# A change to a kernel

A Trainium2 kernel in Tile for eight cores. Each change is traced through the code before it is run; then its result is given, and at the end why.

## The inputs

From the reference program:

~~~python
D_MODEL = 1024
BATCH = 1
SEQ = 2048
DEPTH = 1
CHUNK = 64
D_MIX = D_MODEL
HEAD_DIM = 64
NORM_EPS = 1e-6
RWKV_WIDTH = D_MIX // 2
RWKV_HEADS = RWKV_WIDTH // HEAD_DIM
DECAY_LORA = 32
ICLR_LORA = 32
GATE_LORA = 96
RWKV_COLS = 3 * RWKV_WIDTH + DECAY_LORA + ICLR_LORA + GATE_LORA
GN_EPS = 64e-5
ATT_WIDTH = D_MIX - RWKV_WIDTH
ATT_Q_HEADS = ATT_WIDTH // HEAD_DIM
ATT_KV_HEADS = 2
ATT_GROUP = ATT_Q_HEADS // ATT_KV_HEADS
WINDOW = 128
WINDOW_CHUNKS = WINDOW // CHUNK
KEY_BAND = WINDOW_CHUNKS * CHUNK
ATT_COLS = (ATT_Q_HEADS + 2 * ATT_KV_HEADS) * HEAD_DIM
IN_COLS = RWKV_COLS + ATT_COLS
REL_BUCKETS = 32
REL_MAX_DIST = 128
NEG_INF = -1e30
N_GROUPS = 4
EXPERTS_PER_GROUP = 8
N_EXPERTS = N_GROUPS * EXPERTS_PER_GROUP
TOP_K = 2
D_EXPERT = D_MODEL // 2
ROW_BLOCK = 128
kernel_name = "hybrid_rwkv7_swa_sink_hmoe_block"
~~~

The reference program's inputs, by name, type and shape, before any split over the cores:

~~~text
x: bfloat16 [1, 2048, 1024]
c: bfloat16 [1, 1024]
ada_w: bfloat16 [1, 1024, 6144]
ada_b: bfloat16 [1, 6144]
norm1_g: bfloat16 [1, 1024]
w_in: bfloat16 [1, 1024, 2464]
rwkv_shift_mix: bfloat16 [1, 1696]
rwkv_w0: bfloat16 [1, 512]
rwkv_w2: bfloat16 [1, 32, 512]
rwkv_a0: bfloat16 [1, 512]
rwkv_a2: bfloat16 [1, 32, 512]
rwkv_g2: bfloat16 [1, 96, 512]
rwkv_k_k: bfloat16 [1, 512]
rwkv_k_a: bfloat16 [1, 512]
rwkv_r_k: bfloat16 [1, 8, 64]
rwkv_ln_w: bfloat16 [1, 512]
rwkv_ln_b: bfloat16 [1, 512]
q_norm_g: bfloat16 [1, 64]
k_norm_g: bfloat16 [1, 64]
attn_sinks: bfloat16 [1, 8]
rel_bias: bfloat16 [32, 8]
w_out: bfloat16 [1, 1024, 1024]
norm2_g: bfloat16 [1, 1024]
router_grp_w: bfloat16 [1, 1024, 4]
router_grp_b: bfloat16 [1, 4]
router_exp_w: bfloat16 [1, 1024, 32]
router_exp_b: bfloat16 [1, 32]
exp_w1: bfloat16 [1, 32, 1024, 512]
exp_w3: bfloat16 [1, 32, 1024, 512]
exp_w2: bfloat16 [1, 32, 512, 1024]
~~~

## The kernel

This version passes the check below. Parts that the changes do not touch are left out, as marked.

~~~python
import numpy as np
import ml_dtypes
import concourse.bass as bass
from concourse import mybir
from concourse.replica_groups import get_cc_xor_peer_info
from concourse.kernels.custom_comms.mesh import (
    tile_mesh_allgather_device,
    tile_mesh_alltoall_device,
)
F32, BF, I32, U32 = mybir.dt.float32, mybir.dt.bfloat16, mybir.dt.int32, mybir.dt.uint32
AF = mybir.ActivationFunctionType
OP = mybir.AluOpType
AX = mybir.AxisListType
GROUPS = [list(range(8))]
SYNC = mybir.DependencyInfo(mybir.DependencyClass.Sync, mybir.DependencyReason.DATA)
POOL_SP = [mybir.EngineType.Pool, mybir.EngineType.SP]
DBG = False
STOP = 99
LN20 = float(np.log(2.0**20))
C0 = float(0.5 * np.exp(-0.5))
NBLK = 39
NSTA = 4
NUNC = 14
NEG = -1e30
def input_shard_spec():
    ax = ("core_a", "core_b", "hbm")
    return {"ada_w": (None, None, ax), "ada_b": (None, ax)}
def _bucket(rel):
    half, exact = 16, 8
    b = np.where(rel > 0, half, 0)
    n = np.abs(rel)
    nf = np.maximum(n, 1).astype(np.float32)
    import math
    large = exact + (np.log(nf / np.float32(exact)) / np.float32(math.log(128 / exact)) * np.float32(half - exact)).astype(np.int32)
    large = np.minimum(large, half - 1)
    return b + np.where(n < exact, n, large)
def _consts():
# ... lines 38 to 51 left out
    iota = np.tile(np.arange(128)[None], (128, 1))
# ... lines 53 to 60 left out
def kernel(tc, ins, outs):
    nc = tc.nc
    PE, V, S, G = nc.tensor, nc.vector, nc.scalar, nc.gpsimd
    out = outs[0]
    pid = nc.partition_id()
    def T(pool, shape, dt, name, **kw):
        return pool.tile(list(shape), dt, name=name, tag=kw.pop("tag", name), **kw)
    def dump(name, ap, shape, dt):
        if DBG:
            d = nc.dram_tensor("dbg_" + name, list(shape), dt)
            nc.sync.dma_start(d[:], ap)
# ... lines 72 to 76 left out
    evc = [0]
    def evac(o, i):
        evc[0] += 1
        if evc[0] % 2:
            V.tensor_copy(o, i)
        else:
            S.copy(o, i)
    def mm(o, l, r, start, stop, **kw):
        PE.matmul(o, lhsT=l, rhs=r, start=start, stop=stop, **kw)
    from contextlib import ExitStack
    with ExitStack() as st:
        per = st.enter_context(tc.tile_pool(name="per", bufs=1))
        ap_ = st.enter_context(tc.tile_pool(name="ap", bufs=2, space=bass.MemoryType.PSUM))
        yps = [None]
        pps = [tc.alloc_tile_pool(name="pp", bufs=6, space=bass.MemoryType.PSUM)]
        def PS(name, dt=F32, alt=False, yb=False):
            if yb:
                return yps[0].tile([128, 512], dt, name=name, tag="yb")
            return (ap_ if alt else pps[0]).tile([128, 512 if dt == F32 else 1024], dt, name=name, tag="alt" if alt else "mm")
        cbf = T(per, [128, cbf_np.shape[1]], BF, "cbf")
        cf = T(per, [128, cf_np.shape[1]], F32, "cf")
        iotab = T(per, [128, 128], BF, "iotab")
# ... lines 99 to 114 left out
        iota = cf[:, 192:320]
# ... lines 116 to 122 left out
        tmp_pool = st.enter_context(tc.tile_pool(name="tmp", bufs=2))
        mix = tc.alloc_tile_pool(name="mix", bufs=1)
        wop = tc.alloc_tile_pool(name="wop", bufs=1, side="right")
        w_out = T(wop, [128, 8, 1024], BF, "w_out")
        stB = tc.alloc_tile_pool(name="stB", bufs=1, side="right")
        wkP = tc.alloc_tile_pool(name="wkP", bufs=1)
        stQ = tc.alloc_tile_pool(name="stQ", bufs=1)
        st1 = tc.alloc_tile_pool(name="st1", bufs=1)
# ... lines 131 to 248 left out
        dense = nc.dram_tensor("dense", [2560 * 1024], BF)
# ... lines 250 to 276 left out
        st1 = tc.alloc_tile_pool(name="st1b", bufs=1, reuse_waits="tile")
# ... lines 278 to 298 left out
        mhalf = mh1
        def project(cols, tok, name):
            ps = PS(name)
            m = cols.stop - cols.start
            n = tok.stop - tok.start
            for k in range(8):
                mm(ps[0:m, 0:n], w_in[:, k, cols], hT[:, k, tok], k == 0, k == 7)
            return ps
        def shift(ps, m, col, o):
            t_ = tmp_pool.tile([128, 256], F32, name="sh", tag="sh")
            S.activation(t_[0:m], ps[0:m, 0:256], AF.Copy, scale=pc[0:m, col:col + 1])
            V.scalar_tensor_tensor(o, ps[0:m, 1:257], pomm[0:m, col:col + 1], t_[0:m], OP.mult, OP.add)
# ... lines 311 to 380 left out
        AR = T(wkP, [128, 4, 2, 2, 128], BF, "AR")
# ... lines 382 to 413 left out
        AKV = T(wkP, [128, 2, 8, 2, 64], BF, "AKV")
        Vt = T(wkP, [128, 2, 8, 64], BF, "Vt")
        def ttok(src, dst):
            ps = PS("ptt", BF)
            for j in range(2):
                for i in range(4):
                    PE.transpose(ps[:, (j * 4 + i) * 128:(j * 4 + i + 1) * 128], src(i, j), idb)
            pv = ps[:].rearrange("p (j h n) -> p j h n", j=2, h=8)
            for j in range(2):
                evac(dst(j), pv[:, j])
# ... lines 424 to 428 left out
        wk = tc.alloc_tile_pool(name="wk", bufs=1, reuse_waits="tile")
        X = T(wk, [128, 16, 4, 128], BF, "X")
        for u in range(16):
# ... lines 432 to 444 left out
            else:
                V.scalar_tensor_tensor(x01, ps[:, 0:256], iv, mask4[:, 0:256], OP.mult, OP.mult)
                V.tensor_mul(x23, ps[:, 256:512], mask4[:, 0:256])
        pn = PS("pnk", alt=True)
        mm(pn[:, 0:320], bones, ksq[:], True, True)
        G.tensor_copy(ki[:, 0:1], X[:, 14, 0, 0:1])
# ... lines 451 to 460 left out
        mcol = T(stB, [128, 32], F32, "mcol")
        for q, col in enumerate((modT[:, 16:24], G2c[:], modT[:, 24:32], modT[:, 40:48])):
            V.tensor_copy(mcol[:, q * 8:q * 8 + 8], col)
        ps = PS("pmr", alt=True)
        PE.transpose(ps[0:32, 0:128], mcol[:], idf)
        mrow = T(stB, [32, 128], F32, "mrow")
        V.tensor_copy(mrow[:], ps[0:32, 0:128])
        rows_d = nc.dram_tensor("rows_d", [4, 1024], F32)
# ... lines 469 to 472 left out
        V.tensor_copy(wrf[:], wr[:])
        V.tensor_mul(wrg[:], wrf[:], G2c[:].unsqueeze(2).broadcast_to([128, 8, 36]))
        ps = PS("prc", alt=True)
        for k in range(8):
            PE.matmul(ps[:, 0:36], lhsT=modT[:, 24 + k:25 + k].broadcast_to([128, 128]), rhs=wrf[:, k],
                      start=(k == 0), stop=(k == 7))
        V.tensor_tensor(rcst[:], ps[:, 0:36], rb[:], OP.add)
        scr = nc.dram_tensor("relscr", [4, 128 * 191], BF)
        bsb = T(stQ, [128, 4, 191], BF, "bsb", tag="ksq")
        for i in range(4):
            pr = PS("prel", alt=True)
            rl = T(stQ, [32, 2, 64], BF, "rl%d" % i, tag="rl")
            V.tensor_copy(rl[:], relb[:, 2 * i:2 * i + 2].unsqueeze(2).broadcast_to([32, 2, 64]))
            mm(pr[:, 0:191], rl[:].rearrange("p a b -> p (a b)"), oh[:], True, True)
            evac(bsb[:, i], pr[:, 0:191])
# ... lines 488 to 498 left out
        TT = T(wk, [128, 16, 128], BF, "TT")
        P1 = T(wk, [128, 16, 128], BF, "P1")
        def b4(ap):
            return ap.unsqueeze(1).broadcast_to([128, 4, 128])
        for q in range(4):
            us = slice(4 * q, 4 * q + 4)
# ... lines 505 to 510 left out
        for l in range(1, 6):
            bb = 2 ** l
            def half(ap, w):
                return ap.rearrange("p u (k w b) -> p (u k) w b", w=2, b=bb)[:, :, w, :]
            for q in range(4):
                us = slice(4 * q, 4 * q + 4)
                Nm = T(wk, [128, 4, 128], BF, "Nm%d" % q, bufs=2)
                (V if l < 3 else G).tensor_tensor(Nm[:], X[:, us, 0], b4(lvl[l]), OP.mult)
                ps = PS("pl1")
                for u in range(4):
                    mm(ps[:, u * 128:(u + 1) * 128], Nm[:, u], Tm[:, 4 * q + u], True, True)
                S.copy(P1[:, us], ps[:].rearrange("p (u t) -> p u t", u=4))
            for q in range(4):
# ... lines 524 to 534 left out
                V.tensor_add(half(TT[:, us], 1), ps2[:, 0:256].rearrange("p (k b) -> p k b", b=bb), half(TT[:, us], 1))
        G.tensor_copy(khat[:, :, 0:1], TT[:, 15, 126:128].unsqueeze(2))
        for g in range(2):
            for hh in range(2):
                G.tensor_tensor(khat[hh * 64:hh * 64 + 64, g], kaf[g * 64:g * 64 + 64], ki[g * 64:g * 64 + 64], OP.mult)
        pps[0].release()
        yp = tc.alloc_tile_pool(name="yp", bufs=1, space=bass.MemoryType.PSUM, reuse_waits="tile")
        pps[0] = tc.alloc_tile_pool(name="pp2", bufs=4, space=bass.MemoryType.PSUM, reuse_waits="tile")
# ... lines 543 to 549 left out
        V.tensor_tensor(Bk[:].rearrange("p j h n -> p (j h) n"), ps[:].rearrange("p (u n) -> p u n", n=64),
                        inv[:].unsqueeze(2).broadcast_to([128, 16, 64]), OP.mult)
        ttok(lambda i, j: Kh[:, i, 2 * j:2 * j + 2].rearrange("p c t -> p (c t)"), lambda j: Kk[:, j])
        for j in range(2):
# ... lines 554 to 557 left out
        WU = T(wkP, [128, 2, 8, 2, 64], BF, "WU")
# ... lines 559 to 567 left out
        G.tensor_tensor(Dc[:], Pe[:, :, :, 64:65].broadcast_to([128, 4, 4, 64]),
                        idc.unsqueeze(1).unsqueeze(1).broadcast_to([128, 4, 4, 64]), OP.mult)
        Mbd = T(mix, [128, 4, 4, 128], BF, "Mbd")
        NM = T(mix, [128, 4, 4, 64], BF, "NM")
# ... lines 572 to 587 left out
        for c in range(4):
            nxt = T(wkP, [128, 4, 192], BF, "cmb%d" % (c % 2), tag=("Bh", "Kh")[c % 2])
            for i2 in range(2):
                ps = PS("pcm")
                for a in range(2):
# ... lines 593 to 596 left out
                    elif c < 3:
                        mm(ps[:, o_:o_ + 192], Mbd[:, c, i], cur[:, i], True, True)
                    else:
                        mm(ps[:, o_:o_ + 64], Mbd[:, c, i], cur[:, i, 0:64], True, True)
                        mm(ps[:, o_ + 64:o_ + 192], cur[:, i, 64:192], Mbd[:, c, i], True, True)
                pv = ps[:, 0:384].rearrange("p (a n) -> p a n", a=2)
                dst = mine if c == 3 else nxt
                ii = slice(2 * i2, 2 * i2 + 2)
                if c == 0:
                    V.tensor_copy(dst[:, ii, 0:64], NM[:, 0, ii])
                else:
                    V.tensor_add(dst[:, ii, 0:64], pv[:, :, 0:64], NM[:, c, ii])
                S.copy(dst[:, ii, 64:192], pv[:, :, 64:192])
# ... lines 610 to 613 left out
        for i in range(4):
            ps = PS("pq", alt=True)
            for k in range(8):
                mm(ps[:, 0:256], w_in[:, k, 1696 + i * 128:1824 + i * 128], hT[:, k, 64:320], k == 0, False)
# ... lines 618 to 624 left out
        qrs = T(stQ, [128, 16], F32, "qrs")
        pn = PS("pnq", alt=True)
        for i in range(4):
            for c in range(4):
# ... lines 629 to 633 left out
        Vb = T(stQ, [128, 4, 128], BF, "Vb")
        ps = PS("pva", alt=True)
        for c in range(4):
            for k in range(8):
# ... lines 638 to 640 left out
        p2 = tc.alloc_tile_pool(name="p2", bufs=1, side="right", reuse_waits="tile")
        w2p = tc.alloc_tile_pool(name="w2p", bufs=1, side="right", reuse_waits="tile")
        w2s = T(w2p, [128, 8, 2, 1024], BF, "w2s")
        at = tc.alloc_tile_pool(name="at", bufs=4, side="right", reuse_waits="tile")
        allm = T(p2, [128, 9, 768], BF, "allm")
        G.memset(allm[:, 0], 0.0)
        tile_mesh_allgather_device(tc, allm[:, 1:9], mine[:].rearrange("p i n -> p (i n)"),
                                   "R p f -> S p R f", replica_groups=GROUPS)
        pr4 = pid // 2
        hcol = (pid % 2) * 256
        V.tensor_copy(w2s[:, :, 0, 0:1], allm[:, 8, 64:72].unsqueeze(2))
        src = ins["exp_w2"][0].rearrange("(m f) d n -> f m d n", f=4)[bass.ds(pr4, 1), :, bass.ds(hcol, 256), :]
        for m_ in range(8):
            nc.sync.dma_start(w2s[:, (m_ % 2) * 4 + m_ // 2], src[:, m_].rearrange("o (k p) n -> p (o k) n", p=128))
        yb = [yp.tile([128, 2, 4, 64], F32, name="yb%d" % p_, tag="yb%d" % p_) for p_ in range(2)]
# ... lines 656 to 674 left out
        for j in range(2):
            G.tensor_tensor(gw[:, j], gate[:, j], lnw[:], OP.mult)
            G.tensor_tensor(gb[:, j].rearrange("p (h n) -> p h n", h=8), Vt[:, j],
                            bon[:, j].unsqueeze(2).broadcast_to([128, 8, 64]), OP.mult)
            G.tensor_tensor(gb[:, j], gb[:, j], lnb[:], OP.add)
            G.tensor_tensor(gb[:, j], gb[:, j], gate[:, j], OP.mult)
# ... lines 681 to 683 left out
        for c in range(4):
            ps = PS("plg", alt=True)
            for i in range(4):
                mm(ps[:, i * 128:(i + 1) * 128], qbd[:, i * 4 + c].rearrange("p a t -> p (a t)"),
                   khat[:, i // 2, c * 64:c * 64 + 128], True, True)
            lg = T(at, [128, 4, 128], F32, "lg")
            for i in range(4):
                V.scalar_tensor_tensor(lg[:, i], ps[:, i * 128:(i + 1) * 128], qrs[:, 4 * i + c:4 * i + c + 1],
                                       biast[:, 0 if c == 0 else 1, i], OP.mult, OP.add)
            mx = T(at, [128, 4], F32, "mx")
            V.tensor_reduce(mx[:], lg[:], AX.X, OP.max)
            V.tensor_tensor(mx[:], mx[:], sinkf[:], OP.max)
            V.tensor_tensor(lg[:], lg[:], mx[:].unsqueeze(2).broadcast_to([128, 4, 128]), OP.subtract)
            S.activation(lg[:], lg[:], AF.Exp)
            es = T(at, [128, 4], F32, "es")
            V.tensor_sub(es[:], sinkf[:], mx[:])
            S.activation(es[:], es[:], AF.Exp)
            lgs.append((lg, es))
        av = allm[:].rearrange("p r (i n) -> p r i n", i=4)
        for r in range(1, 7):
            ps = PS("psc")
# ... lines 705 to 709 left out
        V.tensor_copy(Sl[:, 0].rearrange("p (i n) -> p i n", i=4),
                      allm[:, bass.ds(pidv, 1)].rearrange("p r (i n) -> p (r i) n", i=4)[:, :, 0:64])
        for c in range(3):
            ps = PS("psl")
            for i in range(4):
                mm(ps[:, i * 64:(i + 1) * 64], Mbd[:, c, i], Sl[:, c, i * 64:(i + 1) * 64], True, True)
            V.tensor_add(Sl[:, c + 1].rearrange("p (i n) -> p i n", i=4),
                         ps[:, 0:256].rearrange("p (i n) -> p i n", i=4), NM[:, c])
        for c in range(4):
            lg, es = lgs[c]
            dn = T(at, [128, 4], F32, "dn")
            V.tensor_reduce(dn[:], lg[:], AX.X, OP.add)
            V.tensor_add(dn[:], dn[:], es[:])
            V.reciprocal(dn[:], dn[:])
            pr_ = T(at, [128, 4, 128], BF, "pr_", bufs=2)
            G.tensor_tensor(pr_[:], lg[:], dn[:].unsqueeze(2).broadcast_to([128, 4, 128]), OP.mult)
            pt = PS("ppt", BF, alt=True)
            for i in range(4):
                PE.transpose(pt[:, i * 128:(i + 1) * 128], pr_[:, i], idb)
            prT = T(at, [128, 4, 128], BF, "prT", bufs=2)
            S.copy(prT[:], pt[:, 0:512].rearrange("p (i q) -> p i q", i=4))
            po = PS("po", alt=True)
            for i in range(4):
                for hh in range(2):
                    mm(po[hh * 64:hh * 64 + 64, i * 64:(i + 1) * 64], Vb[:, c, (i // 2) * 64:(i // 2) * 64 + 64],
                       prT[:, i, hh * 64:hh * 64 + 64], True, True)
            S.copy(yT[:, 4:8, c * 64:(c + 1) * 64], po[:, 0:256].rearrange("p (i t) -> p i t", i=4))
        at.release()
        wk.release()
        stQ.release()
        wkP.release()
        w13p = tc.alloc_tile_pool(name="w13p", bufs=1, side="right", reuse_waits="tile")
        lt = tc.alloc_tile_pool(name="lt", bufs=1, reuse_waits="tile")
        yc = T(lt, [128, 2, 4, 2, 64], F32, "yc")
        ysq = T(lt, [128, 2, 4, 2, 64], F32, "ysq", tag="x1T")
        mu = T(lt, [128, 2, 4, 2], F32, "mu")
        vr = T(lt, [128, 2, 4, 2], F32, "vr")
        mu2 = T(lt, [128, 2, 4, 2], F32, "mu2")
        ytok = T(lt, [128, 2, 512], BF, "ytok")
        gt1r = T(lt, [128, 1024], F32, "gt1r")
        G2r = T(lt, [128, 1024], F32, "G2r")
        sh2r = T(lt, [128, 1024], F32, "sh2r")
        for q, row in enumerate((gt1r, G2r, sh2r)):
            nc.sync.dma_start(row[:], rows_d[q:q + 1].broadcast_to([128, 1024]))
        w13 = T(w13p, [128, 8, 8, 2, 256], BF, "w13")
        V.tensor_copy(w13[:, 0:6, 0, :, 0:1], allm[:, 8, 64:76].rearrange("p (m w) -> p m w", w=2).unsqueeze(3))
        def w13_load(e):
            for w_, nm in enumerate(("exp_w1", "exp_w3")):
                src = ins[nm][0].rearrange("(m f) d n -> f m d n", f=4)[bass.ds(pr4, 1), (e % 4) * 2 + e // 4, :, bass.ds(hcol, 256)]
                nc.sync.dma_start(w13[:, e, :, w_, :], src.rearrange("o (k p) n -> p (o k) n", p=128))
        for e in range(6):
            w13_load(e)
        for c in range(4):
            j, t_ = c // 2, slice((c % 2) * 64, (c % 2) * 64 + 64)
            for h in range(8):
                par, i = h % 2, h // 2
                p_ = slice(par * 64, par * 64 + 64)
                mm(yb[par][t_, j, i], RqT[p_, i, j, t_], Sl[p_, c, i * 64:(i + 1) * 64], False, True, skip_group_check=True)
        x1 = T(p2, [128, 2, 1024], F32, "x1", tag="allm")
        for par in range(2):
            S.activation(ysq[:, :, :, par], yb[par][:], AF.Square)
            V.tensor_reduce(mu[:, :, :, par], yb[par][:], AX.X, OP.add)
        S.activation(warm[:], ysq[:, 0, 0, 1, 0:1], AF.Sqrt, scale=0.0, bias=eps6[:])
        V.tensor_scalar(mu[:], mu[:], 1.0 / 64, None, OP.mult)
        V.tensor_tensor(mu2[:], mu[:], mu[:], OP.mult)
        V.tensor_reduce(vr[:], ysq[:], AX.X, OP.add)
        V.scalar_tensor_tensor(vr[:], vr[:], 1.0 / 64, mu2[:], OP.mult, OP.subtract)
        S.activation(vr[:], vr[:], AF.Sqrt, bias=epsg[:])
        V.reciprocal(vr[:], vr[:])
        V.scalar_tensor_tensor(mu2[:], mu[:], -1.0, vr[:], OP.mult, OP.mult)
        for j in range(2):
            for i in range(4):
                for par in range(2):
                    sc, bi = vr[:, j, i, par:par + 1], mu2[:, j, i, par:par + 1]
                    if par:
                        S.activation(yc[:, j, i, par], yb[par][:, j, i], AF.Identity, scale=sc, bias=bi)
                    else:
                        V.tensor_scalar(yc[:, j, i, par], yb[par][:, j, i], sc, bi, OP.mult, OP.add)
        for j in range(2):
            eng = G if j else V
            ycf = yc[:, j].rearrange("p i a n -> p (i a n)")
            eng.tensor_tensor(ycf, ycf, gw[:, j], OP.mult)
            eng.tensor_tensor(ytok[:, j], ycf, gb[:, j], OP.add)
        pop = {}
        for j in range(2):
            for n in range(2):
                pop[j, n] = PS("pop")
                for k in range(4, 8):
                    mm(pop[j, n][:], yT[:, k, j * 128:(j + 1) * 128], w_out[:, k, n * 512:(n + 1) * 512], k == 4, False)
        pt = PS("pyt", BF, alt=True)
        for j in range(2):
            for i in range(4):
# ... lines 802 to 805 left out
        for j in range(2):
            for n in range(2):
# ... lines 808 to 811 left out
                V.tensor_tensor(x1[:, j, ns], ps[:], gt1r[:, ns], OP.mult)
                (V if j else G).tensor_tensor(x1[:, j, ns], x1[:, j, ns], x_own[:, j, ns], OP.add)
        dump("x1", x1[:], [128, 2, 1024], F32)
        x1T = T(lt, [128, 8, 256], F32, "x1T")
# ... lines 816 to 860 left out
        V.tensor_copy(gif[:], gi8[:, :, 0])
        V.tensor_tensor(goh[:], gif[:].unsqueeze(2).broadcast_to([128, 2, 4]),
                        iota[:, 0:4].unsqueeze(1).broadcast_to([128, 2, 4]), OP.is_equal)
        V.tensor_scalar(goh[:], goh[:], 1.0, -NEG, OP.subtract, OP.mult)
        for j in range(2):
            V.tensor_tensor(lgt[:, j, 8:40].rearrange("p (g e) -> p g e", g=4), lgt[:, j, 8:40].rearrange("p (g e) -> p g e", g=4),
                            goh[:, j].unsqueeze(2).broadcast_to([128, 4, 8]), OP.add)
            V.max(e8[:, j], lgt[:, j, 8:40])
            V.max_index(ei8[:, j], e8[:, j], lgt[:, j, 8:40])
        V.tensor_copy(eif[:], ei8[:, :, 0:2])
        V.tensor_tensor(ge_[:], lgt[:, :, 0:4], g8[:, :, 0:1].broadcast_to([128, 2, 4]), OP.subtract)
        S.activation(ge_[:], ge_[:], AF.Exp)
        V.tensor_reduce(gs[:], ge_[:], AX.X, OP.add)
        V.reciprocal(gs[:], gs[:])
        V.tensor_sub(ed[:], e8[:, :, 1], e8[:, :, 0])
        S.activation(ed[:], ed[:], AF.Exp)
        V.tensor_scalar(ww[:, :, 0], ed[:], 1.0, None, OP.add)
        V.reciprocal(ww[:, :, 0], ww[:, :, 0])
        V.tensor_mul(ww[:, :, 0], ww[:, :, 0], gs[:])
        V.tensor_mul(ww[:, :, 1], ww[:, :, 0], ed[:])
        for j in range(2):
            V.tensor_scalar(Gt[:, j], iota[:, 0:32], eif[:, j, 0:1], ww[:, j, 0:1], OP.is_equal, OP.mult)
            V.tensor_scalar(oh2[:, j], iota[:, 0:32], eif[:, j, 1:2], ww[:, j, 1:2], OP.is_equal, OP.mult)
            V.tensor_add(Gt[:, j], Gt[:, j], oh2[:, j])
        for j in range(2):
            G.tensor_tensor(h2b[:, j], xss[j][:], sh2r[:], OP.add)
        dump("Gt", Gt[:], [128, 2, 32], F32)
        dump("h2b", h2b[:], [128, 2, 1024], BF)
        gall = T(p2, [128, 16, 32], F32, "gall")
        tile_mesh_allgather_device(tc, gall[:].rearrange("p (r j) e -> p r (j e)", r=8),
                                   Gt[:].rearrange("p j e -> p (j e)"), "R p f -> S p R f", replica_groups=GROUPS, stream="gate")
        G.tensor_copy(w13[:, 6:8, 0, :, 0:1], gall[:, 0, 0:4].rearrange("p (m w) -> p m w", w=2).unsqueeze(3))
        V.scalar_tensor_tensor(h2b[:, 0, 0:1], gall[:, 0, 0:1], 0.0, h2b[:, 0, 0:1], OP.mult, OP.add)
        h2d = nc.dram_tensor("h2d", [128, 16 * 1024], BF)
        h2d_rows = h2d[:].rearrange("p (t d) -> (p t) d", t=16)
        tile_mesh_allgather_device(tc, h2d[:].rearrange("p (r f) -> p r f", r=8),
                                   h2b[:].rearrange("p j d -> p (j d)"), "R p f -> S p R f", replica_groups=GROUPS)
        for e in range(6, 8):
            w13_load(e)
        lt.release()
        mix.release()
        mo = tc.alloc_tile_pool(name="mo", bufs=1, reuse_waits="tile")
        cmask = T(mo, [128, 8, 16], F32, "cmask")
        G.memset(cmask[:], 1.0)
        G.memset(cmask[:, :, 0:1], 0.0)
        dmp = T(mo, [128, NBLK + 1], F32, "dmp")
        V.tensor_scalar(dmp[:].rearrange("p (a b) -> p a b", b=4), iota[:, 0:4].unsqueeze(1).broadcast_to([128, (NBLK + 1) // 4, 4]),
                        128.0, dumpc[:], OP.mult, OP.add)
        dmp = dmp[:, 0:NBLK]
        thr = T(mo, [128, 16], F32, "thr")
        V.tensor_scalar(thr[:], iota[:, 0:16], 128.0, 64.0, OP.mult, OP.add)
        sbase = T(mo, [128, 8], F32, "sbase")
        G.tensor_scalar(sbase[:], iota[:, 0:8], 64.0, 128.0, OP.mult, OP.add)
        send = T(mo, [128, 8], F32, "send")
        G.tensor_scalar(send[:], iota[:, 0:8], 64.0, 192.0, OP.mult, OP.add)
        sdel = T(mo, [128, 8], F32, "sdel")
        G.tensor_scalar(sdel[:], iota[:, 0:8], -64.0, 448.0, OP.mult, OP.add)
        gsel = T(mo, [128, 16, 8], F32, "gsel")
        V.tensor_copy(gsel[:].rearrange("p t (s g) -> p t g s", s=2),
                      gall[:, :, bass.ds(pidv // 2, 8, step=4)].rearrange("p t (g s) -> p t g s", s=2))
        hm = T(mo, [128, 16, 8], BF, "hm")
        V.tensor_scalar(hm[:], gsel[:], 0.0, None, OP.is_gt)
        psx = PS("pcnt")
        hmf = hm[:].rearrange("p t m -> p (t m)")
        mm(psx[:, 128:256], aones, hmf, True, True)
        mm(psx[:, 0:128], triu, hmf, True, True)
        tot = T(mo, [128, 8, 16], F32, "tot")
        cum = T(mo, [128, 8, 16], F32, "cum")
        V.tensor_copy(tot[:], psx[:, 128:256].rearrange("p (t m) -> p m t", m=8))
        V.tensor_tensor_scan(cum[:].rearrange("p m t -> p (m t)"), cmask[:].rearrange("p m t -> p (m t)"),
                             tot[:].rearrange("p m t -> p (m t)"), 0.0, OP.mult, OP.add)
        cmp_ = T(mo, [128, 8, 16], F32, "cmp_")
        nbm = T(mo, [128, 8], F32, "nbm")
        V.tensor_tensor(cmp_[:], cum[:, :, 15:16].broadcast_to([128, 8, 16]),
                        thr[:].unsqueeze(1).broadcast_to([128, 8, 16]), OP.is_gt)
        V.tensor_reduce(nbm[:], cmp_[:], AX.X, OP.add)
        V.tensor_scalar(nbm[:, 3:5], nbm[:, 3:5], 1.0, None, OP.max)
        cnb = T(mo, [128, 8], F32, "cnb")
        one8 = T(mo, [128, 8], F32, "one8")
        G.memset(one8[:], 1.0)
        V.tensor_tensor_scan(cnb[:], one8[:], nbm[:], 0.0, OP.mult, OP.add)
        base = T(mo, [128, 8], F32, "base")
        V.tensor_tensor(base[:], cnb[:], nbm[:], OP.subtract)
        V.scalar_tensor_tensor(base[:], base[:], 128.0, sdel[:], OP.mult, OP.add)
        V.tensor_sub(cum[:], cum[:], tot[:])
        V.tensor_tensor(cum[:], cum[:], sbase[:].unsqueeze(2).broadcast_to([128, 8, 16]), OP.add)
        slot = T(mo, [128, 16, 8], F32, "slot")
        past = T(mo, [128, 16, 8], F32, "past")
        V.tensor_tensor(slot[:], psx[:, 0:128].rearrange("p (t m) -> p t m", m=8), cum[:].rearrange("p m t -> p t m"), OP.add)
        V.tensor_tensor(past[:], slot[:], send[:].unsqueeze(1).broadcast_to([128, 16, 8]), OP.is_ge)
        V.tensor_tensor(past[:], past[:], base[:].unsqueeze(1).broadcast_to([128, 16, 8]), OP.mult)
        V.tensor_tensor(slot[:], slot[:], past[:], OP.add)
        V.tensor_mul(slot[:], slot[:], hm[:])
        sl1 = T(mo, [128, 16, 2], F32, "sl1")
        V.tensor_reduce(sl1[:], slot[:].rearrange("p t (s g) -> p t s g", s=2), AX.X, OP.add)
        sli = T(mo, [128, 32], I32, "sli")
        bli = T(mo, [128, 32], I32, "bli")
        blk = T(mo, [128, 32], F32, "blk")
        pos = T(mo, [128, 32], F32, "pos")
        V.tensor_copy(sli[:], sl1[:].rearrange("p t s -> p (t s)"))
        V.tensor_single_scalar(bli[:], sli[:], 7, OP.logical_shift_right)
        V.tensor_copy(blk[:], bli[:])
        V.scalar_tensor_tensor(pos[:], blk[:], -128.0, sl1[:].rearrange("p t s -> p (t s)"), OP.mult, OP.add)
        vals = T(mo, [128, 16, 2, 2], BF, "vals")
        wgt = T(mo, [128, 16, 2], F32, "wgt")
        V.tensor_reduce(wgt[:], gsel[:].rearrange("p t (s g) -> p t s g", s=2), AX.X, OP.add)
        V.tensor_copy(vals[:, :, :, 0], wgt[:])
        V.tensor_sub(vals[:, :, :, 1], wgt[:], vals[:, :, :, 0])
        mt = tc.alloc_tile_pool(name="mt", bufs=1, reuse_waits="tile")
        part1 = T(mt, [128, 1], F32, "part1")
        V.tensor_scalar(part1[:], cf[:, 320:321], 1.0, None, OP.add)
        tc_ = T(mt, [128, 16, 2, NBLK + 1], BF, "tc_")
        G.tensor_copy(tc_[:].rearrange("p t s b -> p t (s b)"), iota[:, 0:16].unsqueeze(2).broadcast_to([128, 16, 2 * (NBLK + 1)]))
        npos = T(mt, [128, 32], F32, "npos")
        rv = T(mt, [128, 4, 32, NBLK + 1], BF, "rv")
        boh = T(mt, [128, 32, NBLK + 1], BF, "boh")
        poh = T(mt, [128, 32, 128], BF, "poh")
        V.tensor_scalar(npos[:], pos[:], -1.0, None, OP.mult)
        vf_ = vals[:].rearrange("p t s q -> p (t s) q")
        tcf = tc_[:].rearrange("p t s b -> p (t s) b")
        psl = PS("pslots")
        NB1 = NBLK + 1
        def onehot(t):
            if t % 16 < 11:
                V.tensor_scalar(poh[:, t], iotab[:], pos[:, t:t + 1], None, OP.is_equal)
            else:
                ab = T(mt, [128, 128], BF, "ab", bufs=2)
                S.activation(ab[:], iotab[:], AF.Abs, bias=npos[:, t:t + 1])
                S.activation(poh[:, t], ab[:], AF.Relu, bias=one8[:, 0:1], scale=-1.0)
        for t0 in (0, 16):
            h = slice(t0, t0 + 16)
            V.tensor_tensor(boh[:, h], iota[:, 1:NB1 + 1].unsqueeze(1).broadcast_to([128, 16, NB1]),
                            blk[:, h].unsqueeze(2).broadcast_to([128, 16, NB1]), OP.is_equal)
            for q in range(2):
                G.tensor_tensor(rv[:, 2 + q, h], boh[:, h], vf_[:, h, q:q + 1].broadcast_to([128, 16, NB1]), OP.mult)
            V.tensor_scalar(rv[:, 0, h], boh[:, h], part1[:], None, OP.mult)
            V.tensor_tensor(rv[:, 1, h], boh[:, h], tcf[:, h], OP.mult)
            for t in range(t0, t0 + 16):
                onehot(t)
        for t in range(32):
            mm(psl[:, 0:4 * NB1], poh[:, t], rv[:, :, t], t == 0, t == 31)
        regf = T(mt, [128, NBLK, 7], F32, "regf")
        regg = T(mo, [128, NBLK], F32, "regg")
        regs = T(mo, [128, NBLK + 1], I32, "regs")
        V.tensor_tensor(regf[:], iota[:, 0:NBLK].unsqueeze(2).broadcast_to([128, NBLK, 7]),
                        cnb[:, 0:7].unsqueeze(1).broadcast_to([128, NBLK, 7]), OP.is_ge)
        V.tensor_reduce(regg[:], regf[:], AX.X, OP.add)
        V.tensor_copy(regs[:, 1:NBLK + 1], regg[:])
        V.tensor_scalar(regs[:, 0:1], cnb[:, 7:8], float(NSTA), None, OP.add)
        lst = T(mo, [128, 4, NBLK], F32, "lst")
        V.tensor_copy(lst[:], psl[:, 0:4 * NB1].rearrange("p (a b) -> p a b", a=4)[:, :, 0:NBLK])
        ig = T(mo, [128, NBLK], I32, "ig")
        isc = T(mo, [128, NBLK], I32, "isc")
        emp = T(mo, [128, NBLK], F32, "emp")
        igf = T(mo, [128, NBLK], F32, "igf")
        iof = T(mo, [128, NBLK], F32, "iof")
        rw = T(mo, [128, NBLK], F32, "rw")
        V.scalar_tensor_tensor(igf[:], lst[:, 0], 16.0, lst[:, 1], OP.mult, OP.add)
        V.tensor_scalar(ig[:], igf[:], -16.0, 0.0, OP.add, OP.max)
        V.tensor_scalar(igf[:], igf[:], -16.0, 0.0, OP.add, OP.max)
        V.tensor_scalar(emp[:], lst[:, 0], 0.5, None, OP.is_lt)
        V.tensor_tensor(iof[:], emp[:], dmp, OP.mult)
        V.tensor_tensor(isc[:], iof[:], igf[:], OP.add)
        V.tensor_add(rw[:], lst[:, 2], lst[:, 3])
        dump("ig", ig[:], [128, NBLK], I32)
        dump("isc", isc[:], [128, NBLK], I32)
        dump("rw", rw[:], [128, NBLK], F32)
        dump("regs", regs[:], [128, NBLK + 1], I32)
        pps[0].release()
        yp.release()
        yps[0] = tc.alloc_tile_pool(name="ydn", bufs=2, space=bass.MemoryType.PSUM, reuse_waits="tile")
        pps[0] = tc.alloc_tile_pool(name="pp3", bufs=4, space=bass.MemoryType.PSUM, reuse_waits="tile")
        mt.release()
        mb = tc.alloc_tile_pool(name="mb", bufs=2, reuse_waits="tile")
        nb = nc.values_load(regs[0:1, 0:1], min_val=0, max_val=NBLK)
        w13f = w13[:].rearrange("p m k w n -> p (m k w n)")
        w2f = w2s[:].rearrange("p m k n -> p (m k n)")
        bst = {}
        dense_rows = dense[:].rearrange("(r d) -> r d", d=1024)
        scat = {}
        HALF = (slice(0, 64), slice(64, 128))
        def gather(b, tag="X_"):
            X_ = T(mb, [128, 1024], BF, "X_", bufs=3)
            G.indirect_dma_start(X_[:], None, h2d_rows, bass.IndirectOffsetOnAxis(ap=ig[:, b:b + 1], axis=0),
                                 bounds_check=2047, oob_is_err=False)
            XT = T(mb, [128, 8, 128], BF, "XT", tag="T" + tag, bufs=3 if tag == "X_" else 1)
            if b:
                nc.sync.dma_start_transpose(out=XT[:], in_=X_[:])
            else:
                pt = PS("pxt", BF, alt=True)
                for k in range(8):
                    PE.transpose(pt[:, k * 128:(k + 1) * 128], X_[:, k * 128:(k + 1) * 128], idb)
# ... lines 1053 to 1055 left out
        def up(b):
            XT = bst[b][0]
            pu = PS("pu")
            if b < NSTA:
                ev = None
                for k in range(8):
                    for i, h in enumerate(HALF):
                        o_ = (2 * b + i) * 4096 + k * 512
                        mm(pu[h], XT[:, k, h], w13f[:, o_:o_ + 512], k == 0, k == 7)
            else:
                ev = nc.tensor.value_load(regs[0:1, 1 + b - NSTA:2 + b - NSTA], min_val=0, max_val=7)
                for k in range(8):
                    mm(pu[:], XT[:, k], w13f[:, bass.ds(ev * 4096 + k * 512, 512)], k == 0, k == 7)
# ... lines 1069 to 1073 left out
        def down(b):
# ... lines 1075 to 1078 left out
            HT = T(mb, [128, 2, 128], BF, "HT")
            S.copy(HT[:], pt2[:, 0:256].rearrange("p (k t) -> p k t", k=2))
            Y_ = T(mb, [128, 1024], BF, "Y_", bufs=4)
            for n in range(2):
                ns = slice(n * 512, (n + 1) * 512)
                pd = PS("pd", yb=True)
                for k in range(2):
                    if b < NSTA:
                        for i, h in enumerate(HALF):
                            o_ = (2 * b + i) * 2048 + k * 1024 + n * 512
                            mm(pd[h], HT[:, k, h], w2f[:, o_:o_ + 512], k == 0, k == 1)
                    else:
                        mm(pd[:], HT[:, k], w2f[:, bass.ds(ev * 2048 + k * 1024 + n * 512, 512)], k == 0, k == 1)
                V.scalar_tensor_tensor(Y_[:, ns], pd[:], rw[:, b:b + 1], gt2r[:, ns], OP.mult, OP.mult)
            scat[b] = G.indirect_dma_start(dense_rows, bass.IndirectOffsetOnAxis(ap=isc[:, b:b + 1], axis=0), Y_[:], None,
                                           bounds_check=2559, compute_op=OP.add)
            if 0 < b < NUNC and b != NSTA:
                tc.declare_no_dep(scat[b].ins, scat[b - 1].ins, reason="rows differ")
            if b <= NUNC:
                for q in (2, 3):
                    if b - q in scat:
                        tc.add_manual_dep(scat[b].ins, scat[b - q].ins.name, SYNC, reason="rows may agree")
        def run(bs, after):
            bs_ = bs + after
            up(bs[0])
            for n_, b in enumerate(bs):
                if n_ + 3 < len(bs_) and bs_[n_ + 3] not in bst:
                    gather(bs_[n_ + 3], "Xn%d" % bs_[n_ + 3] if bs_[n_ + 3] in after else "X_")
                if n_ + 1 < len(bs):
                    up(bs[n_ + 1])
                down(b)
        gs_ = [2, 3, 4, 6, 10]
        b0, groups = NUNC, []
        for g_ in gs_:
            groups.append(list(range(b0, b0 + g_)))
            b0 += g_
        assert b0 == NBLK
        for b in range(3):
            gather(b)
        run(list(range(NUNC)), groups[0][:2])
        def rest(groups):
            if groups:
                with tc.If(nb > groups[0][0]):
                    after = groups[1][:2] if groups[0][0] == NUNC else []
                    for b in (groups[0] + after)[:3]:
                        if b not in bst:
                            gather(b, "Xn%d" % b if b in after else "X_")
                    run(groups[0], after)
                    rest(groups[1:])
# ... lines 1128 to 1132 left out
        fin = tc.alloc_tile_pool(name="fin", bufs=1, side="right", reuse_waits="tile")
# ... lines 1134 to 1139 left out
        with tc.collective(replica_groups=GROUPS, shared_outs=[r_[:] for r_ in rcv], sems=4) as cc:
            for q, (j, n) in enumerate(parts):
                inc = cc.remote_dma_broadcast_einops(rcv[q][:], dview[:, :, j, n, :], remote_sem=cc.sems[q],
                                                     rearrange="R p S f -> S p R f")
                tc.add_manual_dep(cc.last_trigger.ins, scat[NUNC - 2].ins.name, SYNC, reason="all rows")
            for q in range(4):
                cc.wait_inc(cc.sems[q], inc, acquire=[rcv[q][:]])
        for q, (j, n) in enumerate(parts):
            ps = PS("pfin")
            for r in range(8):
                mm(ps[:], idb, rcv[q][:, r], r == 0, r == 7)
            V.tensor_add(ob[q][:], ps[:], x1[:, j, n * 512:(n + 1) * 512])
        with tc.collective(replica_groups=GROUPS, shared_outs=[g_[:] for g_ in gath], sems=4, stream="out",
                           alternate_barrier_sems=True) as cc:
            for q, (j, n) in enumerate(parts):
                for arm in tc.SwitchCoreId(POOL_SP, n=128):
                    r = arm.logical % 8
                    if r:
                        peer = get_cc_xor_peer_info(arm.logical, r)
                        cc.remote_dma(gath[q][:, r - 1], ob[q][:], remote_sem=cc.sems[q], pid=peer.peer_pid,
                                      routing_id=peer.peer_routing_id, dma_engine_mask=peer.peer_dma_mask)
                    else:
                        if q == 0:
                            cc.wait_entry_barrier(synchronizes=[])
# ... lines 1164 to 1173 left out
~~~

## The check

Each version is built for the chip and then run in the instruction-level simulator with its race detector on. The run must end, and the outputs must be finite and agree with the reference within bounds. A version can fail by a data race, a semaphore race, a deadlock, NaN or inf, wrong values, a read of memory that it has not written, or a refusal by the build. The simulator fills memory that was never written with NaN and refuses most reads of bytes that still belong to an earlier tile. Tile gives a tile its slot at its first write; tiles of one tag take their slots in the order in which the code first writes them, while other ready work may be reordered; a deadlock over slots is found when the kernel is built.

## Change 1, to the kernel above

~~~diff
--- before.py
+++ after.py
@@ -752,13 +752,14 @@
         for q, row in enumerate((gt1r, G2r, sh2r)):
             nc.sync.dma_start(row[:], rows_d[q:q + 1].broadcast_to([128, 1024]))
         w13 = T(w13p, [128, 8, 8, 2, 256], BF, "w13")
-        V.tensor_copy(w13[:, 0:6, 0, :, 0:1], allm[:, 8, 64:76].rearrange("p (m w) -> p m w", w=2).unsqueeze(3))
-        def w13_load(e):
-            for w_, nm in enumerate(("exp_w1", "exp_w3")):
+        V.tensor_copy(w13[:, :, 0, :, 0:1], allm[:, 8, 64:80].rearrange("p (m w) -> p m w", w=2).unsqueeze(3))
+        def w13_load(e, w2_=(0, 1)):
+            for w_, nm in ((w_, ("exp_w1", "exp_w3")[w_]) for w_ in w2_):
                 src = ins[nm][0].rearrange("(m f) d n -> f m d n", f=4)[bass.ds(pr4, 1), (e % 4) * 2 + e // 4, :, bass.ds(hcol, 256)]
                 nc.sync.dma_start(w13[:, e, :, w_, :], src.rearrange("o (k p) n -> p (o k) n", p=128))
-        for e in range(6):
+        for e in range(7):
             w13_load(e)
+        w13_load(7, (0,))
         for c in range(4):
             j, t_ = c // 2, slice((c % 2) * 64, (c % 2) * 64 + 64)
             for h in range(8):
@@ -889,14 +890,13 @@
         gall = T(p2, [128, 16, 32], F32, "gall")
         tile_mesh_allgather_device(tc, gall[:].rearrange("p (r j) e -> p r (j e)", r=8),
                                    Gt[:].rearrange("p j e -> p (j e)"), "R p f -> S p R f", replica_groups=GROUPS, stream="gate")
-        G.tensor_copy(w13[:, 6:8, 0, :, 0:1], gall[:, 0, 0:4].rearrange("p (m w) -> p m w", w=2).unsqueeze(3))
+        G.tensor_copy(w13[:, 7, 0, 1, 0:1], gall[:, 0, 0:1])
         V.scalar_tensor_tensor(h2b[:, 0, 0:1], gall[:, 0, 0:1], 0.0, h2b[:, 0, 0:1], OP.mult, OP.add)
         h2d = nc.dram_tensor("h2d", [128, 16 * 1024], BF)
         h2d_rows = h2d[:].rearrange("p (t d) -> (p t) d", t=16)
         tile_mesh_allgather_device(tc, h2d[:].rearrange("p (r f) -> p r f", r=8),
                                    h2b[:].rearrange("p j d -> p (j d)"), "R p f -> S p R f", replica_groups=GROUPS)
-        for e in range(6, 8):
-            w13_load(e)
+        w13_load(7, (1,))
         lt.release()
         mix.release()
         mo = tc.alloc_tile_pool(name="mo", bufs=1, reuse_waits="tile")
@@ -942,11 +942,12 @@
         base = T(mo, [128, 8], F32, "base")
         V.tensor_tensor(base[:], cnb[:], nbm[:], OP.subtract)
         V.scalar_tensor_tensor(base[:], base[:], 128.0, sdel[:], OP.mult, OP.add)
-        V.tensor_sub(cum[:], cum[:], tot[:])
-        V.tensor_tensor(cum[:], cum[:], sbase[:].unsqueeze(2).broadcast_to([128, 8, 16]), OP.add)
+        cumx = T(mo, [128, 8, 16], F32, "cumx")
+        G.tensor_sub(cumx[:], cum[:], tot[:])
+        G.tensor_tensor(cumx[:], cumx[:], sbase[:].unsqueeze(2).broadcast_to([128, 8, 16]), OP.add)
         slot = T(mo, [128, 16, 8], F32, "slot")
         past = T(mo, [128, 16, 8], F32, "past")
-        V.tensor_tensor(slot[:], psx[:, 0:128].rearrange("p (t m) -> p t m", m=8), cum[:].rearrange("p m t -> p t m"), OP.add)
+        V.tensor_tensor(slot[:], psx[:, 0:128].rearrange("p (t m) -> p t m", m=8), cumx[:].rearrange("p m t -> p t m"), OP.add)
         V.tensor_tensor(past[:], slot[:], send[:].unsqueeze(1).broadcast_to([128, 16, 8]), OP.is_ge)
         V.tensor_tensor(past[:], past[:], base[:].unsqueeze(1).broadcast_to([128, 16, 8]), OP.mult)
         V.tensor_tensor(slot[:], slot[:], past[:], OP.add)
@@ -972,43 +973,35 @@
         tc_ = T(mt, [128, 16, 2, NBLK + 1], BF, "tc_")
         G.tensor_copy(tc_[:].rearrange("p t s b -> p t (s b)"), iota[:, 0:16].unsqueeze(2).broadcast_to([128, 16, 2 * (NBLK + 1)]))
         npos = T(mt, [128, 32], F32, "npos")
-        rv = T(mt, [128, 4, 32, NBLK + 1], BF, "rv")
-        boh = T(mt, [128, 32, NBLK + 1], BF, "boh")
-        poh = T(mt, [128, 32, 128], BF, "poh")
+        rv = T(mt, [128, 2, 32, NBLK + 1], BF, "rv")
+        rvw = T(mo, [128, 2, 32, NBLK + 1], BF, "rvw")
+        boh = T(mo, [128, 32, NBLK + 1], BF, "boh")
+        poh = T(mo, [128, 32, 128], BF, "poh")
         V.tensor_scalar(npos[:], pos[:], -1.0, None, OP.mult)
         vf_ = vals[:].rearrange("p t s q -> p (t s) q")
         tcf = tc_[:].rearrange("p t s b -> p (t s) b")
         psl = PS("pslots")
         NB1 = NBLK + 1
         def onehot(t):
-            if t % 16 < 11:
-                V.tensor_scalar(poh[:, t], iotab[:], pos[:, t:t + 1], None, OP.is_equal)
-            else:
+            if t % 8 == 0:
                 ab = T(mt, [128, 128], BF, "ab", bufs=2)
                 S.activation(ab[:], iotab[:], AF.Abs, bias=npos[:, t:t + 1])
                 S.activation(poh[:, t], ab[:], AF.Relu, bias=one8[:, 0:1], scale=-1.0)
+            else:
+                (G if t % 4 == 3 else V).tensor_scalar(poh[:, t], iotab[:], pos[:, t:t + 1], None, OP.is_equal)
         for t0 in (0, 16):
             h = slice(t0, t0 + 16)
-            V.tensor_tensor(boh[:, h], iota[:, 1:NB1 + 1].unsqueeze(1).broadcast_to([128, 16, NB1]),
+            E = G if t0 else V
+            E.tensor_tensor(boh[:, h], iota[:, 1:NB1 + 1].unsqueeze(1).broadcast_to([128, 16, NB1]),
                             blk[:, h].unsqueeze(2).broadcast_to([128, 16, NB1]), OP.is_equal)
-            for q in range(2):
-                G.tensor_tensor(rv[:, 2 + q, h], boh[:, h], vf_[:, h, q:q + 1].broadcast_to([128, 16, NB1]), OP.mult)
             V.tensor_scalar(rv[:, 0, h], boh[:, h], part1[:], None, OP.mult)
-            V.tensor_tensor(rv[:, 1, h], boh[:, h], tcf[:, h], OP.mult)
+            E.tensor_tensor(rv[:, 1, h], boh[:, h], tcf[:, h], OP.mult)
             for t in range(t0, t0 + 16):
                 onehot(t)
         for t in range(32):
-            mm(psl[:, 0:4 * NB1], poh[:, t], rv[:, :, t], t == 0, t == 31)
-        regf = T(mt, [128, NBLK, 7], F32, "regf")
-        regg = T(mo, [128, NBLK], F32, "regg")
-        regs = T(mo, [128, NBLK + 1], I32, "regs")
-        V.tensor_tensor(regf[:], iota[:, 0:NBLK].unsqueeze(2).broadcast_to([128, NBLK, 7]),
-                        cnb[:, 0:7].unsqueeze(1).broadcast_to([128, NBLK, 7]), OP.is_ge)
-        V.tensor_reduce(regg[:], regf[:], AX.X, OP.add)
-        V.tensor_copy(regs[:, 1:NBLK + 1], regg[:])
-        V.tensor_scalar(regs[:, 0:1], cnb[:, 7:8], float(NSTA), None, OP.add)
-        lst = T(mo, [128, 4, NBLK], F32, "lst")
-        V.tensor_copy(lst[:], psl[:, 0:4 * NB1].rearrange("p (a b) -> p a b", a=4)[:, :, 0:NBLK])
+            mm(psl[:, 0:2 * NB1], poh[:, t], rv[:, :, t], t == 0, t == 31)
+        lst = T(mo, [128, 2, NBLK], F32, "lst")
+        V.tensor_copy(lst[:], psl[:, 0:2 * NB1].rearrange("p (a b) -> p a b", a=2)[:, :, 0:NBLK])
         ig = T(mo, [128, NBLK], I32, "ig")
         isc = T(mo, [128, NBLK], I32, "isc")
         emp = T(mo, [128, NBLK], F32, "emp")
@@ -1021,7 +1014,23 @@
         V.tensor_scalar(emp[:], lst[:, 0], 0.5, None, OP.is_lt)
         V.tensor_tensor(iof[:], emp[:], dmp, OP.mult)
         V.tensor_tensor(isc[:], iof[:], igf[:], OP.add)
-        V.tensor_add(rw[:], lst[:, 2], lst[:, 3])
+        regf = T(mt, [128, NBLK, 7], F32, "regf")
+        regg = T(mo, [128, NBLK], F32, "regg")
+        regs = T(mo, [128, NBLK + 1], I32, "regs")
+        V.tensor_copy(regf[:, 0, 0:1], igf[:, 0:1])
+        V.tensor_tensor(regf[:], iota[:, 0:NBLK].unsqueeze(2).broadcast_to([128, NBLK, 7]),
+                        cnb[:, 0:7].unsqueeze(1).broadcast_to([128, NBLK, 7]), OP.is_ge)
+        V.tensor_reduce(regg[:], regf[:], AX.X, OP.add)
+        V.tensor_copy(regs[:, 1:NBLK + 1], regg[:])
+        V.tensor_scalar(regs[:, 0:1], cnb[:, 7:8], float(NSTA), None, OP.add)
+        psw = PS("pwts", alt=True)
+        for q in range(2):
+            V.tensor_copy(rvw[:, q, 0, 0:1], isc[:, 0:1])
+            V.tensor_tensor(rvw[:, q], boh[:], vf_[:, :, q:q + 1].broadcast_to([128, 32, NB1]), OP.mult)
+        for t in range(32):
+            mm(psw[:, 0:2 * NB1], poh[:, t], rvw[:, :, t], t == 0, t == 31)
+        V.tensor_copy(rw[:], psw[:, 0:NBLK])
+        V.tensor_add(rw[:], psw[:, NB1:NB1 + NBLK], rw[:])
         dump("ig", ig[:], [128, NBLK], I32)
         dump("isc", isc[:], [128, NBLK], I32)
         dump("rw", rw[:], [128, NBLK], F32)
~~~

### Trace

1. Hunks, in order.
 - w13: the V touch covers experts 0..7 instead of 0..5; `w13_load` gains `w2_`; experts 0..6 and the first half of 7 load early.
 - gate: the G touch shrinks to `w13[:, 7, 0, 1, 0:1]`; only `w13_load(7, (1,))` stays late.
 - slots: new `cumx` in `mo`, written by G, replaces the in-place `cum`; `slot` reads it.
 - one-hots: `rv` shrinks to 2 planes; `rvw`, `boh` and `poh` are in `mo`; G takes some one-hots and the second half of `boh` and `rv[:, 1]`; `lst` has 2 planes; `regf/regg/regs` move down.
 - weights: new PSUM tile `psw` (tag "alt"), a second 32-matmul group, and `rw` formed from it.

2. w13 shapes. `w13` is [128, 8, 8, 2, 256], so `w13[:, :, 0, :, 0:1]` is [128, 8, 2, 1]. `allm[:, 8, 64:80]` has 16 columns, which split as (8, 2) and gain a last 1. These agree. `allm` has 9 rows of 768, so index 8 and columns 64:80 are inside; the allgather into `allm[:, 1:9]` writes them. `x1` shares the tag "allm", but its tile and first write come later in the code than this read.

3. w13 coverage. With the default `w2_=(0, 1)` the generator yields (0, "exp_w1"), (1, "exp_w3"), as before. Trips e = 0, 3 and 6 write both halves of those experts. `w13_load(7, (0,))` writes `w13[:, 7, :, 0, :]`, and `(1,)` later writes `w13[:, 7, :, 1, :]`. For e = 7 the source index is 3*2+1 = 7, inside 8. All 16 expert halves are loaded once each. The touched column 0 of k = 0 is overwritten by the load in each case.

4. Does a touch land after its load and spoil a weight? The V touch precedes every early load in the code, and Tile orders write after write. The late G touch hits only e = 7, k = 0, w = 1, column 0, which only the later `(1,)` load covers; the `(0,)` load is at w = 0. Its operands are [128, 1] each, fp32 SBUF to bf16 SBUF, and `gall` is filled by the gate allgather above it. No weight is lost.

5. Can earlier loads wait on something that waits on them? They wait for the touch, hence for `allm`, and for earlier tenants of the `w13p` bytes; those users stand earlier in the code. The gate allgather needs `Gt`, which reads no `w13`. Experts 0..5 already had the same chain, and the added loads only read input tensors from HBM. No cycle appears.

6. cumx. Before, `cum` was decreased by `tot` in place, then `sbase` added. Now `cumx = cum - tot`, then plus `sbase`, both on G, and `slot` adds `cumx` to `psx[:, 0:128]`. All G operands are SBUF tiles; `psx` is read only by V, one PSUM input. `cmp_` reads `cum[:, :, 15:16]`, the inclusive count, and now nothing overwrites it. The two G instructions depend through `cumx`; the Trainium skill (GPSIMD Engine Reference) warns that consecutive Pool instructions are no barrier between cores when one reads another core's partitions. Here each core reads its own partitions, and Tile tracks the dependency besides. Same values.

7. One-hot trips. t = 0: ACT makes |iota − pos|, then relu(1 − that). t = 1, 2: V is_equal. t = 3: 3 % 4 == 3, G. t = 8: ACT again; t = 31: G. ACT gets 0, 8, 16, 24, so `ab` with bufs=2 cycles twice, each read by the next ACT instruction. Positions are 0..127 integers, exact in bf16, so all three routes give 0 or 1. Every `poh[:, t]` is written before its matmul.

8. Is the G form legal? `tensor_scalar` takes bf16 SBUF `iotab`, a [128, 1] fp32 SBUF scalar `pos` and a bf16 SBUF output. The kernel issues G `tensor_scalar` elsewhere; `is_equal` on G is new. The Trainium skill does not say that Pool refuses it, nor that it accepts it. What it forbids is PSUM, and none is used: `boh`, `blk`, `iota`, `tcf` are all SBUF. This remains a residual build risk.

9. boh and rv. t0 = 0: V writes `boh[:, 0:16]`, `rv[:, 0]` and `rv[:, 1]`. t0 = 16: G writes `boh[:, 16:32]` and `rv[:, 1, 16:32]`, V writes `rv[:, 0, 16:32]`. Shapes are [128, 16, 40]. Each half of both planes is complete. The matmul operand `rv[:, :, t]` is [128, 2, 40] against `psl[:, 0:80]`: 80 columns each, within a bank. `lst` takes "(a b)" with a = 2, b = 40, cut to 39.

10. Index consumers. `igf` uses `lst[:, 0]` and `lst[:, 1]`, `emp` uses `lst[:, 0]`; both planes survive. Nothing printed reads `lst[:, 2]` or `lst[:, 3]` any more, since `rw` changed. The sole remaining old producer of the weight planes was the G loop, now removed and replaced by `rvw`.

11. regs. `regf[:, 0, 0:1]` gets a finite `igf`, then all of `regf` is overwritten by the comparison before the reduce. `regs[:, 1:40]` and `regs[:, 0:1]` are both written before `nc.values_load`. `mt.release()` stands after these uses.

12. rvw. For q = 0, column `rvw[:, 0, 0, 0:1]` takes `isc` (int32 to bf16, finite), then the full plane [128, 32, 40] is written from `boh` times `vf_[:, :, 0:1]` broadcast. q = 1 does the same. `vals` holds both parts. The 32 matmuls read `poh[:, t]` and `rvw[:, :, t]`, 80 columns, start at t = 0, stop at t = 31. Both operands are whole.

13. PSUM. `psw` comes from `ap_`, bufs=2. Live pools are `ap_` 2, `yp` 2, `pp2` 4: 8 banks. `psw` therefore has a bank apart from `psl`, and its first matmul clears only its own. `ap_` is not released by `pps[0].release()`. The next printed alt use is "pxt" in `gather(0)`, after both reads of `psw`, so slot order closes.

14. rw. `V.tensor_copy(rw[:], psw[:, 0:NBLK])`, then `V.tensor_add(rw[:], psw[:, NB1:NB1 + NBLK], rw[:])`. The PSUM page states that a second PSUM tensor input reads as zeros; here only one is PSUM, the other is `rw` in SBUF. Columns 0:39 and 40:79 match planes of width 40. High plus low is the old sum.

15. Lifetime. Because `psw` matmuls run late, `poh`, `boh`, `rvw` live in `mo`, not in `mt`, which `mb` replaces. `mt` tiles that remain have tracked readers before the release, and `mb` waits by tile.

16. Space. `mo` gains 5120 + 2560 + 8192 + 512 − 320 (`lst`, padded to 32) = 16064 bytes; `mt` loses 5120 + 2560 + 8192 = 15872, so that peak moves by 192. `mo` with `mb` rises about 16 KB. That total cannot be formed with lines left out; the released `lt` and `mix` held several 4 to 8 KB tiles beside the same right-side pools, which suggests room but does not prove it.

17. Weighing. No ordering, value or lifetime fault follows from the printed lines. The riskiest new access is the late `psw` group reading `poh` and `rvw`, closed by their place in `mo` and by the full-plane write of `rvw[:, q]`. Remaining doubt lies in space during `mb` and in G `is_equal` with a pointer scalar. The forecast is that the version passes.

Verdict before the run: it passes the check (chance of passing: 79 in 100).

### Result

The version was refused by the build.

~~~text
AssertionError: tensor_tensor on nc.gpsimd: is_equal with in0 dt.float32, in1 dt.float32 and out dt.bfloat16 has no Pool-engine datapath: with a floating-point out the Pool engine runs only pow, or add, subtract and mult on floating-point inputs (neuron-cc: NCC_IBIR766 "the Pool engine only supports pow/add/subtract/mult for float TensorTensor", or NCC_IXCG966 / NCC_IXCG083 when in0 is a 32- or 64-bit integer); use nc.vector.tensor_tensor
~~~

## Trying a fix

The message refuses a `tensor_tensor` on `nc.gpsimd` with `is_equal`, two float32 inputs and a bfloat16 output; for a floating-point output it allows Pool only `pow`, `add`, `subtract` and `mult`. Change 1 sets `E = G if t0 else V`. On the trip with `t0` = 16, `E.tensor_tensor(boh[:, h], ...)` compares `iota` and `blk`, both F32, into `boh`, BF: exactly that form. Step 8 weighed only the `tensor_scalar` form of the comparison. The repair can put the `boh` comparison on an engine that has this `tensor_tensor` form, and the message names `nc.vector.tensor_tensor`. The other moved `tensor_tensor` instructions, `rv[:, 1, h]` and the two on `cumx`, use `mult`, `subtract` and `add`, so they stay on G. The `tensor_scalar` one-hots at `t` = 3, 7, 11 and 15 are issued before the refused call, so they stay too.

~~~diff
--- before.py
+++ after.py
@@ -993,5 +993,5 @@
             h = slice(t0, t0 + 16)
             E = G if t0 else V
-            E.tensor_tensor(boh[:, h], iota[:, 1:NB1 + 1].unsqueeze(1).broadcast_to([128, 16, NB1]),
+            V.tensor_tensor(boh[:, h], iota[:, 1:NB1 + 1].unsqueeze(1).broadcast_to([128, 16, NB1]),
                             blk[:, h].unsqueeze(2).broadcast_to([128, 16, NB1]), OP.is_equal)
             V.tensor_scalar(rv[:, 0, h], boh[:, h], part1[:], None, OP.mult)
~~~

Both halves of `boh` are now compared on V, the form the passing kernel used, and no comparison by `tensor_tensor` is left on G. The product into `rv[:, 1, 16:32]` stays on G and waits for V's `boh[:, 16:32]`. No tile or byte is added. A later stage could still refuse the G `tensor_scalar` with `is_equal`, or the extra 16064 bytes of `mo` could fail beside `mb`; both seem less likely than a pass. Chance of passing: 82 in 100.

The patched version was refused by the build.

~~~text
ValueError: Not enough space for pool "mb" with 32 kb per partition, max_allocated=0 in MemoryType.SB. There was 31.9375 kb per partition left
Pool allocated at kernel.py:1043
~~~

### A second try, on top of the first

The first fault is gone: the build now reaches `mb`, and a shortage that the refusal had hidden shows. `mb` needs 32 kb per partition and 31.9375 kb are left, so 0.0625 kb, 64 bytes, are missing. Change 1 keeps `rvw` (5120), `boh` (2560), `poh` (8192) and `cumx` (512) in `mo`, while `lst`, padded to 32, shrinks by 320; `mo` stays allocated beside `mb`, as step 16 suspected. The repair can free these 64 bytes in `mo`, and must leave the late weight matmuls their operands. `past` and `cmp_` are both 512 bytes of F32. The last use of `cmp_` is the V reduction into `nbm`, before the V comparison that first writes `past`. One tag lets both use one slot, and `cumx`, `boh`, `poh` and `rvw` stay as the change made them.

~~~diff
--- before.py
+++ after.py
@@ -947,5 +947,5 @@
         G.tensor_tensor(cumx[:], cumx[:], sbase[:].unsqueeze(2).broadcast_to([128, 8, 16]), OP.add)
         slot = T(mo, [128, 16, 8], F32, "slot")
-        past = T(mo, [128, 16, 8], F32, "past")
+        past = T(mo, [128, 16, 8], F32, "past", tag="cmp_")
         V.tensor_tensor(slot[:], psx[:, 0:128].rearrange("p (t m) -> p t m", m=8), cumx[:].rearrange("p m t -> p t m"), OP.add)
         V.tensor_tensor(past[:], slot[:], send[:].unsqueeze(1).broadcast_to([128, 16, 8]), OP.is_ge)
~~~

`mo` shrinks by 512 bytes, so 33216 bytes are left where `mb` needs 32768, a margin of 448. The shared slot adds only a wait of `past` for the reduction of `cmp_`, which comes earlier on the same engine and depends on nothing that reads `past`, so no cycle over slots arises. What remains is a later pool behind left-out lines, or a fault that only the simulation shows; neither is visible in the printed lines. Chance of passing: 83 in 100.

The patched version passed the check.

The run confirms both repairs together and that `mb` fits; the patched version was not run on a chip. The patch cures the faults for the check. It gives up G's half of the `boh` comparison and the separate slot of `past`. The new wait holds the first write of `past` behind the reduction of `cmp_`; both instructions run on V and the reduction already comes first in the code, so it likely costs little. `cumx` under the tag "cmp_" would free the same 512 bytes, but G would wait for V.

## Why change 1 failed

The rule that decides the first refusal comes from the message: a Pool `tensor_tensor` with a floating-point output has only the listed arithmetic, and no comparison. The builder asserts while the instruction is being created. Before the change, V ran this comparison on both trips. The second rule is about space: pools alive together must fit in one partition, and before the change `mo` held neither `rvw`, `boh`, `poh` nor `cumx`, which left room for `mb`.

On a chip. The build refuses this version, so no program exists and nothing reaches a chip.

The trace in hindsight. Step 8 came closest on the first fault: it doubted `is_equal` on G, but for `tensor_scalar` in `onehot`, the form that the patched version keeps and that passed. Step 9 met the failing instruction ("t0 = 16: G writes `boh[:, 16:32]`") and checked shapes and coverage without naming its operator. Step 8's "What it forbids is PSUM, and none is used: `boh`, `blk`, `iota`, `tcf` are all SBUF" treated memory legality as operator legality. The printed code gave a warning: in the printed passing lines the G `tensor_tensor` calls use `OP.mult` or `OP.add`, while two-tensor comparisons such as `goh`, `cmp_`, `past` and `boh` are on V.

Step 16's sum holds: 16064 bytes added to `mo`, 15872 taken from `mt`. It named `mo` with `mb` as the total that rises, but read room into the released `lt` and `mix`. The second run showed that too little was left. Step 3's "All 16 expert halves" holds: 7 × 2 + 1 + 1.

To carry over. When a change moves a `tensor_tensor` from the Vector engine to GpSimd, check the operator together with the dtypes: by the message, a float output on Pool allows only pow, or add, subtract and mult on float inputs, so a comparison is refused. When it also moves or adds tiles to a longer-lived pool, count them against every pool allocated beside it.
